# A change to a kernel

A Trainium2 kernel in raw Bass. Each change is traced through the code before it is run; then its result is given, and at the end why.

## The inputs

From the reference program:

~~~python
D_MODEL = 1024
BATCH = 1
SEQ = 256
DEPTH = 1
GRID_W = 64
CTX_LEN = 256
N_HEADS = 8
N_KV_HEADS = 2
HEAD_DIM = 128
ROPE_THETA = 10000.0
Q_BLOCK = 128
CONV_DIM = 512
CONV_WIDTH = 31
FFN_DIM = 2816
FFN_CONV_WIDTH = 3
EPS = 1e-6
Q_DIM = N_HEADS * HEAD_DIM
KV_DIM = N_KV_HEADS * HEAD_DIM
IN_DIM = Q_DIM + 2 * KV_DIM + 2 * CONV_DIM + 2 * D_MODEL
SPLITS = (Q_DIM, Q_DIM + KV_DIM, Q_DIM + 2 * KV_DIM, Q_DIM + 2 * KV_DIM + 2 * CONV_DIM)
CHUNK = 64
HEAD_DIM_2 = 64
H_SB = 8
H_CH = 8
W_SB = H_SB * HEAD_DIM_2
W_CH = H_CH * HEAD_DIM_2
MIX_WIDTH = W_SB + W_CH
LOOKBACK = 8
BAND = (LOOKBACK + 1) * CHUNK
REL_CLIP = 128
D_FF = 2816
PLE_DIM = 256
NEG_INF = -1e30
_drawn_inputs = setup_inputs
def setup_inputs(seed=0):
    out = dict(first_inputs(seed))
    for name, value in second_inputs(seed + 1).items():
        if name != "x":
            out[name + "_2"] = value
    return out
def setup_inputs(seed=0):
    import zlib
    import numpy as np
    out = dict(_drawn_inputs(seed))
    spreads = {}
    factors = {'ctx': 3.254,
     'norm1_g': 8.0,
     'q_norm_g': 8.0,
     'k_norm_g': 8.0,
     'conv_dw_b': 6.132,
     'conv_ln_g': 23.648,
     'conv_ln_b': 23.872,
     'norm2_g': 6.739,
     'ffn_dw_b': 8.0,
     'rel_bias_2': 7.431,
     'g_ffn2_pre_2': 2.803,
     'g_ffn2_post_2': 4.09,
     'g_ple_post_2': 3.073}
    for name, (base, spread) in spreads.items():
        noise = np.random.default_rng([zlib.crc32(name.encode()), seed]).standard_normal(out[name].shape)
        drawn = base * np.exp(spread * noise) if base else spread * noise
        out[name] = __import__('jax').numpy.asarray(drawn.astype(out[name].dtype))
    for name, factor in factors.items():
        out[name] = (out[name] * factor).astype(out[name].dtype)
    return out
~~~

## The kernel

This version passes the check below. Parts that the changes do not touch are left out, as marked.

~~~python
from contextlib import ExitStack
import numpy as np
import concourse.bass as bass
from concourse import mybir
P = 128
D = 1024
KD = D // P
T = 256
TT = T // P
HD = 128
NH = 8
NKV = 2
# ... lines 13 to 25 left out
SC = 3 * P
GH = 4
# ... lines 28 to 41 left out
C_ID, C_SEL, C_SUM, C_FIRST, C_TRI, C_NEG, C_AVG, C_COS, C_SIN, C_END = 0, 128, 136, 138, 138, 266, 394, 522, 778, 1160
MOD_BLOCKS = ("modA", "modB")
DOTS = ("scale2", "gate2")
MB, MW = 4, 512
# ... lines 46 to 70 left out
STAGES += [("qa", 2, 2), ("ka", 2, 2), ("va", 2, 2), ("vb", 2, 2), ("stick0", 0, 1), ("qb", 2, 2), ("kb0", 1, 1),
           ("stick1", 0, 1), ("kb1", 1, 1), ("band0", 0, 1), ("band1", 0, 1), ("band2", 0, 1), ("band3", 0, 1),
           ("wout2", 4, 4), ("up2", 22, 22), ("proj", 1, 0), ("down2", 11, 4), ("gate", 4, 4)]
# ... lines 74 to 86 left out
TP = 4
# ... lines 88 to 94 left out
SPLIT, ACC, BANK = {}, {}, []
_s = _free = 0
for _name, _nc, _na in STAGES:
    SPLIT[_name], ACC[_name] = _s, len(BANK)
# ... lines 99 to 131 left out
TOKEN_STAGES = ("kv", "wout", "down0", "down1", "va", "vb", "wout2", "down2", "gate")
# ... lines 133 to 181 left out
for _n, _name in enumerate(("down1", "wout2", "down2")):
    _freed(_name, "f_y", 4 * _n + 1)
for _n, _name in enumerate(("qa", "ka", "qb", "kb0")):
    _freed(_name, "qk2", 2 * _n + 1)
_freed("kb1", "qk2", 8)
_freed("va", "v2", 1)
_freed("vb", "v2", 3)
for _n in range(2):
    _freed(f"stick{_n}", "stick_o", _n + 1)
# ... lines 191 to 193 left out
for _name in ("wout", "down0", "down1", "wout2", "down2", "gate"):
    assert BANK[ACC[_name]] % 2 == 0, _name
for _first, _next in (("wout", "up0"), ("down0", "up1"), ("down1", "qa"), ("wout2", "up2")):
# ... lines 197 to 202 left out
def wide(w, r):
    return (w, r, 2, 0, D)
SOURCE = {"q": [wide("w_in", 2 * r) for r in range(4)],
# ... lines 206 to 215 left out
          "wout2": [wide("w_out_2", 2 * r) for r in range(4)],
# ... lines 217 to 222 left out
for _b, _name in enumerate(MOD_BLOCKS[1:]):
    for _k in range(KD):
        SOURCE[f"{_name}.{_k}"] = [("w_mod", _k, 1, (_b + 1) * MB * MW, MB * MW)]
for _b, _name in enumerate(DOTS):
    SOURCE[_name] = [("w_mod", 0, KD, (4 + _b) * D + 2 * P * _j, 2 * P) for _j in range(4)]
for _j in range(4):
    SOURCE[f"attnout{_j}"] = [square("w_attn_out", 256 * _j)]
for _n, (_gate, _up) in enumerate(((("w_up", 0), ("w_up", F)), (("w_ffn1_gate_2", 0), ("w_ffn1_up_2", 0)),
                                   (("w_ffn2_gate_2", 0), ("w_ffn2_up_2", 0)))):
    SOURCE[f"up{_n}"] = [square(w, c0 + 256 * _j) for _j in range(NPAIR) for w, c0 in (_gate, _up)]
for _n, _name in enumerate(("w_down", "w_ffn1_down_2", "w_ffn2_down_2")):
    SOURCE[f"down{_n}"] = [wide(_name, 2 * r) for r in range(11)]
SEMS = """hi_done lo_done mod_used mod_dot c_in c_sig c_row mod_row mod_ps chunk_used acc_ready const_in rest_in vec_in x_in0 x_in1 ctx_in p_in gain_in table_in
sct_zero silu_c moda_ps xt_in xt_act x0 q_used x0_hi x0_lo mod_out affine1 tables
ss_ready ri_ready xn_ready bt_act bt_dve xf_act xf_dve bx_hi bx_lo xt_ps shift_dve xhi xlo
q_ss v_done q_ri q_norm q_rot q_tps q_t
glu_sig conv_in conv_dve ln_c ln_sq ln_ve ln_r ln_diag ln_n ln_y ln_hi ln_lo
# ... lines 240 to 246 stand in the diff
    ctx = ExitStack()
    with ctx:
        def sb(name, shape, dt=F32, where=ctx):
            return where.enter_context(nc.sbuf_tensor(name, shape, dt))
        raw = [sb(f"raw{i}", [P, CH]) for i in range(NR)]
# ... lines 252 to 259 stand in the diff
        vt = sb("vt", [P, 3, P])
        sct = sb("sct", [P, KD, 32])
        modv = sb("modv", [P, 16, 2])
        mod2 = sb("mod2", [P, 32])
        gainA = sb("gainA", [P, 3, KD])
        small = sb("small", [P, 160])
        ss, ri = small[:, 0:2], small[:, 2:4]
        fss, fri = small[:, 4:6], small[:, 6:8]
        qss, qri = small[:, 8:40], small[:, 40:72]
        nmax, psum_, prec = small[:, 72:74], small[:, 74:76], small[:, 76:78]
        bmax, bsum, brec = small[:, 80:96], small[:, 96:112], small[:, 112:128]
        mss, mri = small[:, 128:132], small[:, 132:136]
        minus_half = small[:, 136:137]
        ssh, ssg = small[:, 144:146], small[:, 146:148]
        fss2 = small[:, 140:144]
# ... lines 275 to 281 stand in the diff
        ph1 = ExitStack()
        QT = sb("QT", [P, NH, T], F32, ph1)
        KT = sb("KT", [P, NKV, 2 * T], F32, ph1)
        V = sb("V", [P, 4, NKV * HD], F32, ph1)
        side_hi = sb("side_hi", [P, KD, T], F32R, ph1)
        side_lo = sb("side_lo", [P, KD, T], F32R, ph1)
        G = sb("G", [P, 16, T], F32, ph1)
        conv_x = sb("conv_x", [P, KC, T + 2 * PAD + 2], F32, ph1)
        cvt_hi = sb("cvt_hi", [P, KC, T], F32R, ph1)
        cvt_lo = sb("cvt_lo", [P, KC, T], F32R, ph1)
        rope = G[:, 8:13, :]
        ph1.close()
        bc = sb("bc", [P, 3, D])
        ph2 = ExitStack()
        hhi = sb("h_hi", [P, KF, T], F32R, ph2)
        hlo = sb("h_lo", [P, KF, T], F32R, ph2)
        phi = sb("p_hi", [P, 2, T], F32R, ph2)
        plo = sb("p_lo", [P, 2, T], F32R, ph2)
        ph2.close()
        ph3 = ExitStack()
        qk2t = [sb(f"qk2_{n}", [P, H2 // 2, T], F32, ph3) for n in ("qa", "ka", "qb", "kb")]
        v2t = [sb(f"v2_{n}", [P, TT, W2], F32, ph3) for n in "ab"]
        toe = sb("toe", [P, H2, SC], F32, ph3)
        MX = sb("MX", [P, TT, D], F32, ph3)
        ph3.close()
        acc = ctx.enter_context(nc.psum_tensor("acc", [P, 2 * NR, 512], F32))
        tp = acc[:, TP:TP + 4, :]
# ... lines 309 to 312 left out
        negtri = consts[:, C_TRI:C_TRI + P]
        negone = consts[:, C_NEG:C_NEG + P]
# ... lines 315 to 327 left out
        xn2 = XN[:, :, :].rearrange("p a b -> p (a b)")
# ... lines 329 to 346 left out
        conv = XN[:, 1, :].rearrange("p (k n) -> p k n", k=KC)
# ... lines 348 to 405 left out
        def _(pool):
# ... lines 407 to 460 left out
            def load_gain(name, slot):
                if gains[0]:
                    pool.wait_ge(s["fgain"], 16 * gains[0])
                pool.dma_start(bc[:, slot, :], bcast(a[name], D)).then_inc(s["fgain"], 16)
                gains[0] += 1
            pool.wait_ge(s["sc_ready"], TT * NH)
            pool.dma_start(bc[:, 1, :], bcast(a["c_row"], D)).then_inc(s["c_in"], 16)
# ... lines 468 to 497 left out
            sp4 = full2[:, 0:GH * SC].rearrange("p (h n) -> p h n", h=GH)
# ... lines 499 to 504 left out
            for g in range(2):
                pool.wait_ge(s["sp_raw"], GH * (g + 1))
                mask(sp4, s["sp_ready"])
                pool.wait_ge(s["a_raw"], GH * (g + 1))
# ... lines 509 to 518 left out
        def _(pe):
# ... lines 520 to 733 left out
            def rope_transposes(u):
# ... lines 735 to 738 left out
                for h in range(heads):
                    mm = pe.transpose(tp[:, u % 4, h * P:(h + 1) * P], half(FULL, 2 * (u % 2))[:, h * P:(h + 1) * P], ident)
# ... lines 741 to 763 left out
            def scores(h):
                for t in range(TT):
# ... lines 766 to 769 left out
                    pe.matmul(tp[:, t, :], QT[:, h, t * P:(t + 1) * P], KT[:, h // 4, :], start=True, stop=True)\
                        .then_inc(s["sc_ready"], 1)
            def prob_transposes(h):
                for t in range(TT):
# ... lines 774 to 776 left out
                    for k in range(4):
                        mm = pe.transpose(tp[:, 2 + t, k * P:(k + 1) * P], half(FULL, t)[:, k * P:(k + 1) * P], ident)
# ... lines 779 to 807 left out
            def ln_broadcast():
# ... lines 809 to 811 left out
                for t in range(TT):
                    mm = pe.matmul(accb(i)[:, t * P:(t + 1) * P], negone, half(XN, 0)[:, t * P:(t + 1) * P], start=True,
# ... lines 814 to 845 left out
            for j in range(4):
                tiles_stage(SPLIT[f"attnout{j}"], ACC[f"attnout{j}"], side_hi, side_lo)
                if j == 1:
                    pe.wait_ge(s["diag"], 1)
                    for b in range(2):
                        bank_free(ACC["g1b"] + b)
                        pe.matmul(accb(ACC["g1b"] + b), negone, half(XN, 2 + b), start=True, stop=True)\
# ... lines 853 to 880 left out
            def gate_transposes(t):
                pe.wait_ge(s["f_x"], 4 + t + 1)
                for k in range(KD):
                    mm = pe.transpose(tp[:, k // 2, (k % 2) * T + t * P:(k % 2) * T + (t + 1) * P],
# ... lines 885 to 900 left out
            def before_chunk(n, c):
                pe.wait_ge(s["h_lo"], NPAIR * n + c + 1)
                if n == 0 and c == 6:
                    pe.wait_ge(s["diag"], 2)
                    pe.wait_ge(s["up_sum"], NPAIR - 1)
                    for b in range(2):
                        pe.matmul(acc[:, 1 + b, :], negone, half(FULL, b), start=True, stop=True)\
# ... lines 908 to 915 left out
            sp4 = full2[:, 0:GH * SC].rearrange("p (h n) -> p h n", h=GH)
            def head2(which, h):
                return qk2t[which][HD2 * (h % 2):HD2 * (h % 2) + HD2, h // 2, :]
            def stick_scores(g):
                pe.wait_ge(s["qk2"], 4)
                if g:
                    pe.wait_ge(s["a_raw"], GH)
                for first in range(0, GH, 2):
                    for h in (first, first + 1):
                        q_, k_ = head2(0, g * GH + h), head2(1, g * GH + h)
                        pe.matmul(tp[:, h, 0:T], k_[:, 0:P], q_[:, :], start=True, stop=True, skip_group_check=True)
                    for h in (first, first + 1):
                        q_, k_ = head2(0, g * GH + h), head2(1, g * GH + h)
# ... lines 929 to 938 stand in the diff
                for h in range(GH):
                    w, v = at(h), vv[:, :, (h0 + h) * HD2:(h0 + h + 1) * HD2]
                    o = acc[:, BANK[i], :]
                    pe.matmul(o[:, h * HD2:(h + 1) * HD2], w[:, 0:P], v[:, 0, :], start=True, stop=True)
                    pe.matmul(o[:, T + h * HD2:T + (h + 1) * HD2], w[:, P:T], v[:, 0, :], start=True, stop=False)
                    mm = pe.matmul(o[:, T + h * HD2:T + (h + 1) * HD2], w[:, T:SC], v[:, 1, :], start=False,
                                   stop=True)
                return mm
            whole_pair("qa", 4)
            pe.wait_ge(s["p_in"], 16)
            pe.wait_ge(s["bx_lo"], 4 * EDGES[4] + 1)
            for t in range(TT):
                for k in range(2):
                    mm = pe.transpose(tp[:, 0, k * T + t * P:k * T + (t + 1) * P],
# ... lines 953 to 964 left out
            pe.wait_ge(s["v2"], TT)
            pe.wait_ge(s["a_ready"], 1)
            weigh_values(ACC["stick0"], lambda h: sp4[:, h, :], v2t[0], 0).then_inc(s["acc_ready"], 1)
# ... lines 968 to 971 left out
            pe.wait_ge(s["a_ready"], 2)
            weigh_values(ACC["stick1"], lambda h: sp4[:, h, :], v2t[0], GH).then_inc(s["acc_ready"], 1)
            bpt = xn2[:, 0:2 * SC].rearrange("p (b n) -> p b n", b=2)
            bt = xn2[:, 1024:1024 + 2 * SC].rearrange("p (b n) -> p b n", b=2)
            def band_scores(pair):
                pe.wait_ge(s["qk2"], 7 + pair // 2)
                if pair:
                    pe.wait_ge(s["b_z"], 4 * pair)
                for h in (2 * pair, 2 * pair + 1):
                    q_, k_ = head2(2, h), head2(3, h)
                    pe.matmul(tp[:, h % 2, 0:P], q_[:, 0:P], k_[:, 0:P], start=True, stop=True)
                for h in (2 * pair, 2 * pair + 1):
                    q_, k_ = head2(2, h), head2(3, h)
                    pe.matmul(tp[:, h % 2, P:SC], q_[:, P:T], k_[:, :], start=True, stop=True).then_inc(s["b_ps"], 1)
            def band_transposes(pair):
                for h in (2 * pair, 2 * pair + 1):
# ... lines 988 to 990 left out
                    for k in range(3):
                        mm = pe.transpose(tp[:, 2 + h % 2, k * P:(k + 1) * P], bpt[:, h % 2, k * P:(k + 1) * P], ident)
                    mm.then_inc(s["b_tps"], 1)
            def band_values(pair):
# ... lines 995 to 997 left out
                for h in (2 * pair, 2 * pair + 1):
# ... lines 999 to 1002 left out
                    mm = pe.matmul(o[:, P + at:P + at + HD2], w[:, T:SC], v[:, 1, :], start=False, stop=True)
                mm.then_inc(s["acc_ready"], 1)
            def mixed(c, t, order):
                w = [r[(SPLIT["wout2"] + c) % NR][:, :].rearrange("p (k n) -> p k n", k=2) for r in (whi, wlo)]
                for k, b in order:
                    i, kk = ACC["wout2"] + 2 * t + b, 2 * c + k
# ... lines 1009 to 1016 left out
            pe.wait_ge(s["v2"], 2 * TT)
# ... lines 1018 to 1022 left out
            chunk_ready(SPLIT["wout2"])
            x_ready(5, 1)
            for pair in range(H2 // 2):
                if pair == 2:
                    chunk_ready(SPLIT["wout2"] + 1)
# ... lines 1028 to 1039 left out
            for c in (2, 3):
                chunk_ready(SPLIT["wout2"] + c)
# ... lines 1042 to 1055 left out
            for k in range(2):
                for t in range(TT):
                    for b in range(2):
                        mm = product(tp[:, 2 * t + b, :], phi[:, k, t * P:(t + 1) * P], plo[:, k, t * P:(t + 1) * P],
# ... lines 1060 to 1088 left out
        def _(act):
            n_split = [0]
            def split(si_slot, raw_slot, landed_at, used):
# ... lines 1092 to 1094 left out
                act.copy(whi[si_slot][:, :], raw[raw_slot][:, :]).then_inc(s["hi_done"], 1)
            chunk_of = [c for c, (what, _) in enumerate(kind) if what == "lo_done"]
            def splits_to(n):
                while n_split[0] < min(n, N_SPLIT):
                    si = n_split[0]
                    c = chunk_of[si]
                    split(si % NR, c % NR, 16 * (c // NR + 1), USED[si - NR] if si >= NR else None)
                    n_split[0] += 1
            def bank_ready(i):
                act.wait_ge(s["acc_ready"], i + 1)
            def x_hi(n, gain, shift, dst, banks=range(4)):
                for b in banks:
                    act.wait_ge(s["xt_ps"], 4 * (0, 1, 5).index(n) + b + 1)
                    ps = acc[:, MIX_BANKS[b] if n == 5 else TP + b, :]
                    if gain is None:
                        ins = act.copy(dst[:, 2 * b:2 * b + 2, :], ps.rearrange("p (k n) -> p k n", k=2))
# ... lines 1111 to 1123 left out
            def edge_hi(n):
                for b in range(4):
                    act.wait_ge(s["xf_act" if b < 2 else "xf_dve"], 8 * EDGES[n] + 4 + 2 * (b % 2) + 2)
                    act.copy(xhi[:, 2 * b:2 * b + 2, :], FULL[:, 2 * b:2 * b + 2, :]).then_inc(s["bx_hi"], 1)
# ... lines 1128 to 1130 left out
            for t in range(TT):
                act.wait_ge(s[f"x_in{t}"], 16)
                act.activation(XN[:, t, :], X[:, t, :], ACT.Square, scale=float(D) ** -0.5,
# ... lines 1134 to 1141 left out
            def first_hi(b):
                act.wait_ge(s["x0"], 2 * b + 2)
                act.copy(xhi[:, 2 * b:2 * b + 2, :], FULL[:, 2 * b:2 * b + 2, :]).then_inc(s["x0_hi"], 1)
            def first_hi1(k):
                act.wait_ge(s["x0"], k + 1)
                act.copy(xhi[:, k, :], FULL[:, k, :]).then_inc(s["x0_hi"], 1)
            def xt_copy(b):
                act.wait_ge(s["xt_ps"], b + 1)
                act.copy(half(FULL, b), acc[:, b, :]).then_inc(s["xt_act"], 1)
# ... lines 1151 to 1186 left out
            def unit_squares(u, i, heads, v_tile):
# ... lines 1188 to 1190 left out
                if v_tile is not None:
                    act.copy(V[:, v_tile, :], accb(i)[:, NKV * HD:2 * NKV * HD]).then_inc(s["v_done"], 1)
                junk = half(XN, 3 if u < 4 else 1)
# ... lines 1194 to 1199 left out
            def unit_out(u):
                act.wait_ge(s["q_tps"], u + 1)
                if u < 4:
                    b, t = u // 2, u % 2
                    dst = QT[:, 4 * b:4 * b + 4, t * P:(t + 1) * P]
                    ps = tp[:, u % 4, :].rearrange("p (h n) -> p h n", h=4)
                else:
                    t = (u - 4 + 2) % 4
                    dst = KT[:, :, t * P:(t + 1) * P]
                    ps = tp[:, u % 4, 0:NKV * P].rearrange("p (h n) -> p h n", h=NKV)
                act.copy(dst, ps).then_inc(s["q_t"], 1)
# ... lines 1211 to 1213 left out
            for j in range(2):
# ... lines 1215 to 1219 left out
                act.activation(half(XN, j), accb(ACC["u"] + 2 * j + 1), ACT.Sigmoid)\
# ... lines 1221 to 1235 left out
            def pv_hi(h):
                bank_ready(ACC[f"pv{h}"])
                act.copy(side_hi[:, h, :], accb(ACC[f"pv{h}"])[:, 0:T]).then_inc(s["a_hi"], 1)
            def g_out(h):
                bank_ready(ACC[f"g{h}"])
                act.copy(G[:, 2 * h:2 * h + 2, :], accb(ACC[f"g{h}"]).rearrange("p (q n) -> p q n", q=2))\
                    .then_inc(s["g_raw"], 1)
            PT = FULL[:, 4:8, :]
            for h in range(NH):
                for t in range(TT):
# ... lines 1246 to 1248 left out
                    act.activation(half(FULL, t), tp[:, t, :], ACT.Exp, bias=nmax[:, t:t + 1],
# ... lines 1250 to 1259 left out
                for t in range(TT):
                    act.wait_ge(s["pt_ps"], TT * h + t + 1)
                    act.copy(PT[:, :, t * P:(t + 1) * P], tp[:, 2 + t, :].rearrange("p (k n) -> p k n", k=4))\
# ... lines 1263 to 1266 left out
                if h == 6:
# ... lines 1268 to 1273 left out
                    act.copy(cvt_hi[:, :, :], QT[:, 0:4, :]).then_inc(s["ln_hi"], 1)
# ... lines 1275 to 1280 left out
            act.activation(XN[:, 0, :], bc[:, 1, :], ACT.Sigmoid).then_inc(s["c_sig"], 1)
# ... lines 1282 to 1285 left out
            for j in range(4):
                splits_to(SPLIT["attnout0"] + 4 + j)
                act.wait_ge(s["mg_full"], j + 1)
                act.copy(xhi[:, 2 * j:2 * j + 2, :], FULL[:, 2 * j:2 * j + 2, :]).then_inc(s["mg_hi"], 1)
                if j == 1:
                    act.wait_ge(s["ln_lo"], 1)
                    for b in range(2):
                        bank_ready(ACC["g1b"] + b)
                        act.copy(bc[:, 0, b * 512:(b + 1) * 512], accb(ACC["g1b"] + b)).then_inc(s["g1b_done"], 1)
# ... lines 1295 to 1300 left out
            def ffn_up(n):
# ... lines 1302 to 1307 left out
                def pair(j, q, first, gate):
                    if n == 0:
                        for o in range(2):
                            w = 2 * j + o
                            act.activation(half(XN, q)[:, o * T:(o + 1) * T], gate[:, o * T:(o + 1) * T],
# ... lines 1313 to 1317 left out
                        act.activation(half(XN, 2 + q), half(XN, q), ACT.Gelu_apprx_tanh).then_inc(s["glu_act"], 1)
                    else:
                        act.activation(half(XN, 2 + q), gate, ACT.Silu).then_inc(s["glu_act"], 1)
# ... lines 1321 to 1325 left out
                    act.copy(hhi[:, bass.ds(2 * j, 2), :],
# ... lines 1327 to 1341 left out
            for b in range(2):
                act.wait_ge(s["g2b_ps"], b + 1)
                act.copy(bc[:, 1, b * 512:(b + 1) * 512], acc[:, 1 + b, :]).then_inc(s["g2b_done"], 1)
            splits_to(SPLIT["up1"])
            def final_square(t, b):
                act.wait_ge(s["res_x"], 4 + 2 * t + b + 1)
                act.activation(xs[:, 2 * t + b, :], X[:, t, b * 512:(b + 1) * 512], ACT.Square,
                               scale=float(D) ** -0.5, accum_out=fin4[:, 2 * t + b:2 * t + b + 1])\
# ... lines 1350 to 1362 left out
            def post(m, name, tiles=(0, 1), parts=None):
                for j in range(2 * tiles[0], 2 * tiles[-1] + 2) if parts is None else parts:
                    i = ACC[name] + j
                    bank_ready(i)
                    act.activation(half(XN, j), accb(i), ACT.Square, scale=float(D) ** -0.5,
# ... lines 1368 to 1376 left out
            def qk_out(w, name, tiles=range(2)):
                for n, j in enumerate(tiles):
                    bank_ready(ACC[name] + n)
                    act.activation(qk2t[w][:, 2 * j:2 * j + 2, :],
                                   accb(ACC[name] + n).rearrange("p (q n) -> p q n", q=2),
                                   ACT.Copy, scale=HD2 ** -0.5 if w % 2 == 0 else 1.0).then_inc(s["qk2"], 1)
            ez = xn2[:, 0:GH * SC].rearrange("p (h n) -> p h n", h=GH)
            sp4 = full2[:, 0:GH * SC].rearrange("p (h n) -> p h n", h=GH)
            def stick_ln(g):
                for h in range(GH):
                    act.wait_ge(s["z_ps"], GH * g + h + 1)
                    act.activation(ez[:, h, :], tp[:, h, 0:SC], ACT.Abs).then_inc(s["z_abs"], 1)
                act.wait_ge(s["z_abs"], GH * (g + 1))
                for h in range(GH):
                    act.activation(ez[:, h, :], ez[:, h, :], ACT.Exp, scale=-1.0).then_inc(s["z_exp"], 1)
# ... lines 1392 to 1397 stand in the diff
                    act.activation(sp4[:, h, :], tp[:, h, 0:SC], ACT.Exp).then_inc(s["a_raw"], 1)
            def v_out(n, name):
                for t in range(TT):
                    bank_ready(ACC[name] + t)
                    act.copy(v2t[n][:, t, :], accb(ACC[name] + t)).then_inc(s["v2"], 1)
            qk_out(0, "qa")
            splits_to(SPLIT["va"] + 1)
            act.wait_ge(s["p_ps"], 1)
            act.copy(phi[:, :, :], tp[:, 0, :].rearrange("p (k n) -> p k n", k=2)).then_inc(s["pt_hi"], 1)
            splits_to(SPLIT["va"] + 2)
            qk_out(1, "ka")
# ... lines 1409 to 1419 stand in the diff
            splits_to(SPLIT["wout2"] + 2)
            qk_out(3, "kb0", (0,))
            splits_to(SPLIT["wout2"] + 3)
            bz = full2[:, 0:2 * SC].rearrange("p (b n) -> p b n", b=2)
            bpt = xn2[:, 0:2 * SC].rearrange("p (b n) -> p b n", b=2)
            bt = xn2[:, 1024:1024 + 2 * SC].rearrange("p (b n) -> p b n", b=2)
            def band_exp(h):
                act.wait_ge(s["b_z"], 2 * (h + 1))
                if h >= 2:
                    act.wait_ge(s["b_tps"], h - 1)
                for t, (lo, hi) in enumerate(((0, P), (P, SC))):
# ... lines 1431 to 1438 left out
            for pair in range(H2 // 2):
                for h in (2 * pair, 2 * pair + 1):
# ... lines 1441 to 1443 left out
                    act.copy(bt[:, h % 2, :], tp[:, 2 + h % 2, 0:SC]).then_inc(s["b_t"], 1)
# ... lines 1445 to 1447 left out
            splits_to(SPLIT["wout2"] + 4)
            x_hi(5, vec("g_out_sb_2", 8), None, xhi, range(2, 4))
            post(1, "wout2", (0,))
            post(1, "wout2", (1,))
# ... lines 1452 to 1459 left out
            def gate_hi(t):
                for b in range(4):
                    act.wait_ge(s["xt_ps"], 4 * (3 + t) + b + 1)
                    act.copy(xhi[:, 2 * b:2 * b + 2, t * P:(t + 1) * P],
                             tp[:, b, :].rearrange("p (k n) -> p k n", k=2)[:, :, t * P:(t + 1) * P])\
# ... lines 1465 to 1469 left out
            for t in range(TT):
                for j in (2 * t, 2 * t + 1):
                    i = ACC["gate"] + j
                    bank_ready(i)
                    act.activation(half(XN, j), accb(i), ACT.Sigmoid).then_inc(s["gate_s"], 1)
                    act.wait_ge(s["e_y"], j + 1)
                    act.activation(MX[:, t, (j % 2) * 512:(j % 2 + 1) * 512], half(XN, j), ACT.Square,
                                   scale=float(D) ** -0.5, accum_out=fss2[:, j:j + 1]).then_inc(s["f_ss"], 1)
        @block.vector
        def _(dve):
# ... lines 1480 to 1485 left out
            def split(slot, raw_slot, n):
                dve.wait_ge(s["hi_done"], n)
                dve.tensor_tensor(wlo[slot][:, :], raw[raw_slot][:, :], whi[slot][:, :], ALU.subtract)\
                    .then_inc(s["lo_done"], 1)
            def splits_to(n):
                while n_split[0] < min(n, N_SPLIT):
                    si = n_split[0]
                    split(si % NR, chunk_of[si] % NR, si + 1)
                    n_split[0] += 1
            def split_half(h):
# ... lines 1496 to 1499 left out
                ins = dve.tensor_tensor(wlo[si % NR][:, at], raw[chunk_of[si] % NR][:, at], whi[si % NR][:, at],
                                        ALU.subtract)
# ... lines 1502 to 1506 left out
            def mean_square(t, source, out, sem):
                dve.tensor_tensor_reduce(XN[:, t, :], source[:, t, :], source[:, t, :], 1.0 / D, EPS, ALU.mult, ALU.add,
                                         out[:, t:t + 1]).then_inc(s[sem], 1)
            def scale_tokens(n, t, source):
                dve.wait_ge(s["ri_ready"], TT * n + t + 1)
                dve.tensor_scalar(XN[:, t, :], source[:, t, :], ri[:, t:t + 1], None, ALU.mult)\
# ... lines 1513 to 1517 left out
            def x_lo(n, gain, shift, dh, dl, banks=range(4)):
                for b in banks:
                    dve.wait_ge(s["xhi"], 4 * (1, 5).index(n) + b + 1)
                    ps = acc[:, MIX_BANKS[b] if n == 5 else TP + b, :]
                    if gain is None:
                        dve.tensor_tensor(dl[:, 2 * b:2 * b + 2, :], ps.rearrange("p (k n) -> p k n", k=2),
                                          dh[:, 2 * b:2 * b + 2, :], ALU.subtract).then_inc(s["xlo"], 1)
                        continue
                    dst = dl if shift is None else FULL
                    for k in (2 * b, 2 * b + 1):
                        ins = dve.scalar_tensor_tensor(dst[:, k, :], ps[:, (k % 2) * T:(k % 2 + 1) * T],
                                                       gain[:, k:k + 1], dh[:, k, :], ALU.mult, ALU.subtract)
# ... lines 1530 to 1547 left out
            def edge_lo(n):
                for b in range(4):
                    dve.wait_ge(s["bx_hi"], 4 * EDGES[n] + b + 1)
                    dve.tensor_tensor(xlo[:, 2 * b:2 * b + 2, :], FULL[:, 2 * b:2 * b + 2, :],
                                      xhi[:, 2 * b:2 * b + 2, :], ALU.subtract).then_inc(s["bx_lo"], 1)
            dve.memset(sct[:, :, :], 0.0).then_inc(s["sct_zero"], 1)
            def mod_row(block):
                bank_ready(MOD_ACC[block])
                dve.tensor_copy(modrow[:, :], accb(MOD_ACC[block])).then_inc(s["mod_row"], 1)
# ... lines 1557 to 1564 left out
            def mod_dots(name, j):
                c, done = POS[name, j], 8 * DOTS.index(name) + 2 * j
                dve.wait_ge(landed[c % NR], 16 * (c // NR + 1))
                for q in range(2):
# ... lines 1569 to 1571 left out
                    dve.tensor_tensor_reduce(XN[:, 0, :], raw[c % NR][:, q * D:(q + 1) * D], bc[:, 1, :], 1.0,
                                             vec("b_mod", 1, 16 + at), ALU.mult, ALU.add, mod2[:, at:at + 1])\
                        .then_inc(s["mod_dot"], 1)
            def first_row(k):
                dve.wait_ge(s["moda_ps"], k + 1)
                dve.tensor_copy(modrow[:, (k % 2) * T:(k % 2 + 1) * T], tp[:, k % 2, 0:T]).then_inc(s["mod_row"], 1)
            def first_out(k):
# ... lines 1579 to 1581 left out
                dve.tensor_tensor(by_part[:, :, k, :], bias[:, :, k, :].broadcast_to([P, 2, 2]),
                                  tp[:, 2, 4 * k:4 * k + 4].rearrange("p (q c) -> p q c", q=2), ALU.add)\
# ... lines 1584 to 1588 left out
            def first_lo(b):
                dve.wait_ge(s["x0_hi"], b + 1)
                dve.tensor_tensor(xlo[:, 2 * b:2 * b + 2, :], FULL[:, 2 * b:2 * b + 2, :], xhi[:, 2 * b:2 * b + 2, :],
                                  ALU.subtract).then_inc(s["x0_lo"], 1)
            def first_lo1(k):
                dve.wait_ge(s["x0_hi"], k)
                dve.tensor_tensor(xlo[:, k, :], FULL[:, k, :], xhi[:, k, :], ALU.subtract).then_inc(s["x0_lo"], 1)
# ... lines 1596 to 1713 left out
            for h in range(NH):
# ... lines 1715 to 1738 left out
                if h == 6:
                    dve.wait_ge(s["ln_r"], 1)
                    for t in range(TT):
                        ins = dve.tensor_scalar(half(XN, 0)[:, t * P:(t + 1) * P], ident, lnv[:, t:t + 1], -1.0,
# ... lines 1743 to 1759 left out
            dve.tensor_tensor(bc[:, 1, :], bc[:, 1, :], XN[:, 0, :], ALU.mult).then_inc(s["c_row"], 1)
# ... lines 1761 to 1764 left out
            diagonal(xn2[:, D:2 * D], 0)
# ... lines 1766 to 1770 left out
            for j in range(4):
# ... lines 1772 to 1782 left out
                dve.tensor_tensor(xlo[:, 2 * j:2 * j + 2, :], FULL[:, 2 * j:2 * j + 2, :], xhi[:, 2 * j:2 * j + 2, :],
                                  ALU.subtract).then_inc(s["mg_lo"], 1)
# ... lines 1785 to 1789 left out
            def residual(name, t, b, gate, first):
# ... lines 1791 to 1793 left out
                dve.tensor_tensor(XN[:, t, at], accb(i), bc[:, gate, at], ALU.mult).then_inc(s["res_y"], 1)
                dve.wait_ge(s["res_y"], n)
                dve.tensor_tensor(X[:, t, at], X[:, t, at], XN[:, t, at], ALU.add).then_inc(s["res_x"], 1)
                dve.wait_ge(s["res_x"], n)
            def half_square(t, b, junk, v, eps, part, sem, out, done):
                if b:
                    dve.wait_ge(s[sem], t + 1)
                    dve.tensor_tensor_reduce(junk, v, v, 1.0 / D, part[:, t:t + 1], ALU.mult, ALU.add,
                                             out[:, t:t + 1]).then_inc(s[done], 1)
                else:
                    dve.tensor_tensor_reduce(junk, v, v, 1.0 / D, eps, ALU.mult, ALU.add,
                                             part[:, t:t + 1]).then_inc(s[sem], 1)
            dve.wait_ge(s["g1b_done"], 2)
            for t in range(TT):
                for b in range(2):
                    residual("wout", t, b, 0, 0)
                    at = slice(b * 512, (b + 1) * 512)
                    half_square(t, b, XN[:, t, at], X[:, t, at], EPS, ssh, "ss_half", ss, "ss_ready")
# ... lines 1812 to 1821 left out
            def ffn_up(n):
# ... lines 1823 to 1826 left out
                def taps(j, q, gate):
                    for tap, (dst, sr) in enumerate((((1, T), (0, T - 1)), ((0, T - 1), (1, T)))):
                        for o in range(2):
# ... lines 1830 to 1833 left out
                            at = half(XN, q)[:, o * T + dst[0]:o * T + dst[1]]
# ... lines 1835 to 1838 left out
                def low_part(j, q):
                    dve.wait_ge(s["h_hi"], pairs + j + 1)
                    dve.tensor_tensor(hlo[:, bass.ds(2 * j, 2), :], half(FULL, q).rearrange("p (o n) -> p o n", o=2),
                                      hhi[:, bass.ds(2 * j, 2), :], ALU.subtract).then_inc(s["h_lo"], 1)
# ... lines 1843 to 1853 left out
                dve.tensor_tensor(half(FULL, 1), accb(i + 1), half(XN, 3), ALU.mult).then_inc(s["h_full"], 1)
                low_part(0, 1)
                with dve.Fori(0, 5) as m:
                    for q in range(2):
# ... lines 1858 to 1866 left out
                        dve.tensor_tensor(half(FULL, q), half(FULL, q), half(XN, 2 + q), ALU.mult)\
# ... lines 1868 to 1879 left out
            diagonal(full2[:, 0:D], 24)
# ... lines 1881 to 1883 left out
            def final_gain(t, b):
                at = slice(b * 512, (b + 1) * 512)
                dve.tensor_tensor(XN[:, t, at], X[:, t, at], bc[:, 2, at], ALU.mult).then_inc(s["fin_g"], 1)
                dve.wait_ge(s["fin_g"], 2 * t + b + 1)
                half_square(t, b, modrow[:, :], XN[:, t, at], 0.0, ssg, "fin_half2", ssg2, "fin_ss2")
            def final_scale(t):
# ... lines 1890 to 1893 left out
                scale_tokens(3, t, XN)
# ... lines 1895 to 1913 left out
            def post(m, name, t, gain, factor, meanwhile=None):
                dve.wait_ge(s["fgain"], 16 * (m + 2))
                for b in range(2):
                    i = ACC[name] + 2 * t + b
                    dve.wait_ge(s["f_ss"], 2 * TT * m + 2 * t + b + 1)
                    dve.scalar_tensor_tensor(XN[:, t, b * 512:(b + 1) * 512], accb(i), factor,
# ... lines 1920 to 1925 left out
                dve.scalar_tensor_tensor(X[:, t, :], XN[:, t, :], fri[:, t:t + 1], X[:, t, :], ALU.mult, ALU.add)\
# ... lines 1927 to 1934 left out
            dve.wait_ge(s["table_in"], 16)
            tin = MX[:, :, :].rearrange("p a b -> p (a b)").rearrange("p (h n) -> p h n", h=H2)
            chain(dve.memset(tin[0:64, :, 0:64], -1e30))
            for h in range(H2):
                dve.tensor_copy(toe[:, h, 0:P], tin[:, h, P - 1::-1])
                ins = dve.tensor_copy(toe[:, h, P:SC], tin[:, h, ::-1])
            chain(ins)
            ez = xn2[:, 0:GH * SC].rearrange("p (h n) -> p h n", h=GH)
            sp4 = full2[:, 0:GH * SC].rearrange("p (h n) -> p h n", h=GH)
            def stick_softplus(g):
                for h in range(GH):
# ... lines 1946 to 1951 stand in the diff
                for t in range(TT):
                    ins = dve.tensor_copy(MX[:, t, g * T:(g + 1) * T], acc[:, BANK[i], t * T:(t + 1) * T])
                ins.then_inc(s["stick_o"], 1)
                dve.wait_ge(s["stick_o"], g + 1)
            splits_to(SPLIT["va"] + 1)
            dve.wait_ge(s["pt_hi"], 1)
            dve.tensor_tensor(plo[:, :, :], tp[:, 0, :].rearrange("p (k n) -> p k n", k=2), phi[:, :, :], ALU.subtract)\
# ... lines 1959 to 1968 stand in the diff
            junk = full2[:, 1024:1024 + W2]
            def band_bias(pair):
                for h in (2 * pair, 2 * pair + 1):
                    dve.wait_ge(s["b_ps"], h + 1)
                    if h >= 2:
                        dve.wait_ge(s["b_exp"], h - 1)
                    for t, (lo, hi) in enumerate(((0, P), (P, SC))):
                        dve.tensor_tensor_reduce(bz[:, h % 2, lo:hi], toe[:, h, lo:hi], tp[:, h % 2, lo:hi], -1.0, 3e38,
                                                 ALU.add, ALU.min, bmax[:, 2 * h + t:2 * h + t + 1])\
                            .then_inc(s["b_z"], 1)
# ... lines 1979 to 2003 left out
            splits_to(SPLIT["wout2"] + 3)
# ... lines 2005 to 2017 left out
            for t in range(TT):
                at = MX[:, t, W2 + T:D]
# ... lines 2020 to 2023 left out
            splits_to(SPLIT["wout2"] + 4)
            x_lo(5, vec("g_out_sb_2", 8), None, xhi, xlo, range(2, 4))
            post(1, "wout2", 0, 1, 1.0)
            norm_tile(5, 0, "f_x", TT + 1)
            post(1, "wout2", 1, 1, 1.0, lambda: edge_x(6, 0, vec("g_ffn2_pre_2", 8)))
# ... lines 2029 to 2036 left out
            for q in range(4):
                dve.tensor_copy(half(FULL, q), tp[:, q, :]).then_inc(s["pw_done"], 1)
            splits_to(SPLIT["gate"] + 2)
            def gate_lo(t):
                for b in range(4):
                    dve.wait_ge(s["xhi"], 4 * (2 + t) + b + 1)
                    at = slice(t * P, (t + 1) * P)
                    dve.tensor_tensor(xlo[:, 2 * b:2 * b + 2, at],
                                      tp[:, b, :].rearrange("p (k n) -> p k n", k=2)[:, :, at],
                                      xhi[:, 2 * b:2 * b + 2, at], ALU.subtract).then_inc(s["xlo"], 1)
# ... lines 2047 to 2053 left out
            for j in range(2 * TT):
                t, at = j // 2, slice(j % 2 * 512, (j % 2 + 1) * 512)
                dve.wait_ge(s["gate_s"], j + 1)
                dve.tensor_tensor(half(XN, j), half(XN, j), half(FULL, j), ALU.mult).then_inc(s["e_y"], 1)
                dve.wait_ge(s["e_y"], j + 1)
                dve.tensor_tensor(half(FULL, j), half(XN, j), bc[:, 1, at], ALU.mult).then_inc(s["out_y"], 1)
# ... lines 2060 to 2098 left out
SHAPES = {"x": (T, D), "ctx": (T, D), "c": (D,), "c_ctx": (D,), "w_mod": (D, 6 * D), "b_mod": (6 * D,),
          "norm1_g": (D,), "w_in": (D, 4608), "q_norm_g": (HD,), "k_norm_g": (HD,), "w_attn_out": (D, D),
          "conv_dw_w": (TAPS, CD), "conv_dw_b": (CD,), "conv_ln_g": (CD,), "conv_ln_b": (CD,),
          "w_conv_out": (CD, D), "w_out": (D, D), "norm2_g": (D,), "w_up": (D, 2 * F), "ffn_dw_w": (3, F),
          "ffn_dw_b": (F,), "w_down": (F, D), "final_g": (D,), "p_2": (T, 256), "g_ffn1_pre_2": (D,),
          "g_ffn1_post_2": (D,), "w_ffn1_gate_2": (D, F), "w_ffn1_up_2": (D, F), "w_ffn1_down_2": (F, D),
          "g_mix_pre_2": (D,), "g_mix_post_2": (D,), "w_in_2": (D, 6 * W2), "g_out_sb_2": (W2,),
          "g_out_ch_2": (W2,), "w_out_2": (D, D), "g_ffn2_pre_2": (D,), "g_ffn2_post_2": (D,),
          "w_ffn2_gate_2": (D, F), "w_ffn2_up_2": (D, F), "w_ffn2_down_2": (F, D), "w_ple_proj_2": (256, D),
          "w_ple_gate_2": (D, D), "g_ple_post_2": (D,)}
def kernel(**inputs):
# ... lines 2110 to 2117 left out
    for c, (name, j) in enumerate(STREAM):
        w, r, k, c0, n = SOURCE[name][j]
        if name in DOTS:
            stream[c] = arrays[w][:, c0:c0 + n].T.reshape(2, P, D).transpose(1, 0, 2).reshape(P, CH)
            continue
        stream[c] = arrays[w][r * P:(r + k) * P, c0:c0 + n].reshape(k, P, n).transpose(1, 0, 2).reshape(P, CH)
    first = arrays["w_mod"][:, 0:2 * D].reshape(KD, P, 2, KD, P).transpose(3, 1, 0, 2, 4)
# ... lines 2125 to 2134 left out
    aps["out"] = nc.dram_tensor("out_0", (T, D), F32, kind="ExternalOutput").ap()
    build(nc, aps)
    r = run_bass_kernel_spmd(nc, [{f"in_{name}": v for name, v in arrays.items()}], core_ids=[0])
    return r.results[0]["out_0"].reshape(1, T, D)
~~~

## The check

Each version is built for the chip and then run in the instruction-level simulator with its race detector on. The run must end, and the outputs must be finite and agree with the reference within bounds. A version can fail by a data race, a semaphore race, a deadlock, NaN or inf, wrong values, a read of memory that it has not written, or a refusal by the build. The simulator fills memory that was never written with NaN and refuses most reads of bytes that still belong to an earlier tile.

## Change 1, to the kernel above

~~~diff
--- before.py
+++ after.py
@@ -240,7 +240,7 @@
 sc_ready nm_ready p_exp p_rec p_scaled pt_ps pt_done a_hi a_lo g_raw g_sig yb_done ya_done mg_full mg_hi mg_lo
 diag g1b_done g2b_ps g2b_done res_y res_x ss_half fin_half2 cv_act cv_dve glu_act g_sum up_sum h_full h_hi h_lo
 fin_sq fin_ss fin_ss2 fin_ri fin_g fin_x f_ss f_ri f_y f_x fgain
-qk2 v2 z_ps z_abs z_exp z_ln sp_raw sp_ready arg_ready a_raw a_ready stick_o
+qk2 v2 z_ps z_abs z_exp z_ln sp_raw sp_ready sp_hi sp_lo tri_r arg_ready a_raw a_ready stick_o
 b_ps b_z b_exp b_tps b_t band_o mx_ss mx_half mx_ri mx_scaled
 p_ps pt_hi pt_lo pw_done gate_s e_y out_y out_x dve_chain pool_chain out_done""".split()
 def build(nc, a):
@@ -252,8 +252,17 @@
         whi = [sb(f"whi{i}", [P, CH], F32R) for i in range(NR)]
         wlo = [sb(f"wlo{i}", [P, CH], F32R) for i in range(NR)]
         X = sb("X", [P, TT, D])
-        XN = sb("XN", [P, TT, D])
-        FULL = sb("FULL", [P, KD, T])
+        phx = ExitStack()
+        XN = sb("XN", [P, TT, D], F32, phx)
+        FULL = sb("FULL", [P, KD, T], F32, phx)
+        modrow = sb("modrow", [P, MW], F32, phx)
+        phx.close()
+        xn_r = sb("xn_r", [P, TT * D], F32R)
+        full_r = sb("full_r", [P, KD * T], F32R)
+        row_r = sb("row_r", [P, MW], F32R)
+        sp_hi = xn_r[:, 0:GH * SC].rearrange("p (h n) -> p h n", h=GH)
+        sp_lo = full_r[:, 0:GH * SC].rearrange("p (h n) -> p h n", h=GH)
+        tri_r, one_r = row_r[:, 0:P], row_r[:, P:2 * P]
         xs = sb("x_parts", [P, KD, 2 * T], F32R)
         xhi, xlo = xs[:, :, 0:T], xs[:, :, T:2 * T]
         consts = sb("consts", [P, C_END])
@@ -275,7 +284,6 @@
         mssh = small[:, 150:152]
         fin4, ssg2 = small[:, 152:156], small[:, 156:158]
         lnv = small[:, 138:140]
-        modrow = sb("modrow", [P, MW])
         ph0 = ExitStack()
         early = [sb(f"early{i}", [P, CH], F32, ph0) for i in range(4)]
         ph0.close()
@@ -929,10 +937,18 @@
                         pe.matmul(tp[:, h, T:SC], k_[:, P:T], q_[:, P:T], start=False, stop=True,
                                   skip_group_check=True).then_inc(s["z_ps"], 1)
             def stick_sums(g):
-                pe.wait_ge(s["sp_ready"], g + 1)
+                pe.wait_ge(s["tri_r"], 2)
                 for h in range(GH):
-                    pe.matmul(tp[:, h, 0:SC], negtri, sp4[:, h, :], start=False, stop=True, skip_group_check=True)
-                    pe.matmul(tp[:, h, P:T], negone, sp4[:, h, T:SC], start=False, stop=True,
+                    pe.wait_ge(s["sp_hi"], GH * g + h + 1)
+                    pe.matmul(tp[:, h, 0:SC], tri_r, sp_hi[:, h, :], start=False, stop=True,
+                              skip_group_check=True)
+                    pe.matmul(tp[:, h, P:T], one_r, sp_hi[:, h, T:SC], start=False, stop=True,
+                              skip_group_check=True)
+                for h in range(GH):
+                    pe.wait_ge(s["sp_lo"], GH * g + h + 1)
+                    pe.matmul(tp[:, h, 0:SC], tri_r, sp_lo[:, h, :], start=False, stop=True,
+                              skip_group_check=True)
+                    pe.matmul(tp[:, h, P:T], one_r, sp_lo[:, h, T:SC], start=False, stop=True,
                               skip_group_check=True).then_inc(s["arg_ready"], 1)
             def weigh_values(i, at, vv, h0):
                 bank_free(i)
@@ -1392,6 +1408,13 @@
                 act.wait_ge(s["z_exp"], GH * (g + 1))
                 for h in range(GH):
                     act.activation(ez[:, h, :], ez[:, h, :], ACT.Ln, bias=1.0).then_inc(s["z_ln"], 1)
+            def stick_hi(g):
+                if g == 0:
+                    act.copy(tri_r, negtri).then_inc(s["tri_r"], 1)
+                    act.copy(one_r, negone).then_inc(s["tri_r"], 1)
+                act.wait_ge(s["sp_ready"], g + 1)
+                for h in range(GH):
+                    act.copy(sp_hi[:, h, :], sp4[:, h, :]).then_inc(s["sp_hi"], 1)
             def stick_exp(g):
                 for h in range(GH):
                     act.wait_ge(s["arg_ready"], GH * g + h + 1)
@@ -1409,11 +1432,14 @@
             splits_to(SPLIT["vb"] + 2)
             stick_ln(0)
             v_out(0, "va")
+            stick_hi(0)
             splits_to(SPLIT["qb"] + 2)
             stick_exp(0)
             v_out(1, "vb")
             splits_to(SPLIT["kb0"] + 1)
             stick_ln(1)
+            splits_to(SPLIT["wout2"])
+            stick_hi(1)
             splits_to(SPLIT["wout2"] + 1)
             qk_out(2, "qb")
             stick_exp(1)
@@ -1946,6 +1972,11 @@
                     dve.wait_ge(s["z_ln"], GH * g + h + 1)
                     dve.scalar_tensor_tensor(sp4[:, h, :], tp[:, h, 0:SC], 0.0, ez[:, h, :], ALU.max, ALU.add)\
                         .then_inc(s["sp_raw"], 1)
+            def stick_lo(g):
+                for h in range(GH):
+                    dve.wait_ge(s["sp_hi"], GH * g + h + 1)
+                    dve.tensor_tensor(sp_lo[:, h, :], sp4[:, h, :], ez[:, h, :], ALU.subtract)\
+                        .then_inc(s["sp_lo"], 1)
             def stick_out(g):
                 i = ACC[f"stick{g}"]
                 bank_ready(i)
@@ -1959,10 +1990,12 @@
                 .then_inc(s["pt_lo"], 1)
             splits_to(SPLIT["vb"] + 2)
             stick_softplus(0)
+            stick_lo(0)
             splits_to(SPLIT["qb"] + 2)
             stick_out(0)
             splits_to(SPLIT["kb0"] + 1)
             stick_softplus(1)
+            stick_lo(1)
             splits_to(SPLIT["wout2"] + 2)
             stick_out(1)
             bz = full2[:, 0:2 * SC].rearrange("p (b n) -> p b n", b=2)
~~~

### Trace

1. Hunks in order.
   - SEMS gains `sp_hi`, `sp_lo`, `tri_r`.
   - `XN`, `FULL` and `modrow` move into `phx`, which is closed. `xn_r`, `full_r` and `row_r` (F32R) are then allocated, with views `sp_hi`, `sp_lo`, `tri_r` and `one_r`. The old `modrow` line goes.
   - PE `stick_sums` becomes a hi pass and a lo pass over tp banks 0..3.
   - ACT gains `stick_hi`, called after `v_out(0, "va")` and after a new `splits_to(SPLIT["wout2"])`.
   - DVE gains `stick_lo`, called after each `stick_softplus`.

2. Layout.
   - `XN` is 2·1024·4 = 8192 bytes per partition, `FULL` is 8·256·4 = 8192, and `modrow` is 2048.
   - `xn_r` has 2048 elements (8192 bytes), `full_r` 8192 and `row_r` 2048, in the same order from the same base.
   - The pairs therefore coincide, by the close-then-allocate pattern that `ph1` and `ph3` also use.
   - `modrow` only moves ahead of other tensors, so the sum and the `ph0` base stay the same and nothing grows.
   - `sp_hi` covers elements 0..1535 of `XN`, which are exactly `ez`. `sp_lo` covers 0..1535 of `FULL`, which are exactly `sp4`. `tri_r` and `one_r` are the first 256 words of `modrow`.

3. Does `stick_hi` write over live `ez`?
   - For g=0, DVE softplus reads `ez[h]` and increments `sp_raw` to 4. Pool waits for 4, masks `sp4` and raises `sp_ready` to 1.
   - ACT waits `sp_ready` ≥ 1 and copies `sp4[h]` into `sp_hi[h]`, so all four reads of `ez` are finished.
   - For g=1 the numbers are 8 and 2, and the same chain holds.

4. What does `stick_lo` read?
   - `dve.tensor_tensor(sp_lo[:, h, :], sp4[:, h, :], ez[:, h, :], ALU.subtract)` reads `ez`, whose bytes now hold the rounded high part.
   - The wait is `sp_hi` ≥ 4g+h+1: 1 for the first trip, 3 for h=2 of g=0, and 8 for the last. ACT increments once per h, eight in all, so the values agree.
   - The result is masked sp minus its high part, as intended. The name `ez` looks wrong at first, but the bytes are right.
   - The output coincides exactly with `sp4[h]`. `tensor_tensor` has no 2-port mode by the Trainium skill's VectorE page, so both streams advance element by element.
   - ACT's read of `sp4[h]` is complete before the overwrite, because its increment is attached to the copy.

5. PE reads.
   - `tri_r` ≥ 2 covers both constant copies.
   - The hi pass waits `sp_hi` 1..4, then 5..8. The lo pass waits `sp_lo` 1..4, then 5..8, and raises `arg_ready` to the same totals as before.
   - Both operands of each new matmul are F32R, each written by an instruction whose output is F32R. -1 and 0 survive the rounding. Width 384 stays within a bank's 512 columns.

6. PSUM accumulation.
   - In `stick_scores` the matmul over `0:T` has start=True and clears the bank's bits. The `T:SC` matmul overwrites and sets its own columns.
   - All the new matmuls use start=False and so add. The contribution is tri·(hi+lo) plus one·(hi+lo) in `P:T`, each once, which equals the old sum.
   - Bank conflict: the hi matmul into bank h begins after `sp_hi`, hence after the DVE's PSUM reads for all four heads (`sp_raw` = 4) and ACT's Abs reads. `stick_lo` touches no PSUM.
   - `stick_exp` reads bank h after `arg_ready` h. At that time PE writes only h+1 and above, in other banks.

7. Is `sp4[h]` overwritten by Exp while `sp_lo` is still needed?
   - ACT waits `arg_ready` 4g+h+1, which is attached to the last matmul that reads `sp_lo[h]`. Matmuls complete in order, so the `tri_r` matmul on the same slice is done too. Heads h+1 and above are separate bytes.
   - That chain also contains the DVE's write through `sp_lo`, so the two writes are ordered.

8. Is `sp_hi` of group 0 safe from `stick_ln(1)`?
   - ACT's Abs into `ez` waits `z_ps` ≥ 5. PE issues those scores after waiting `a_raw` ≥ 4, which needs `arg_ready` 4.
   - All hi and lo matmuls of group 0, and the DVE reads of `ez` behind them, are therefore complete.
   - `sp4` is written by softplus(1) only after `stick_out(0)`, whose `bank_ready` means that `weigh_values` has read the weights.

9. After group 1.
   - Band code writes `bpt` over `XN` 0..767 from ACT, after `stick_exp(1)`, so past `arg_ready` 8.
   - DVE writes `bz` over `FULL` after `stick_out(1)`, so past the value matmuls. Both are closed by those calls.

10. The `modrow` bytes.
   - The last printed use is the junk output in `final_gain`, a DVE write in the final norm of the first block. Its `fin_half2` or `fin_ss2` increment is followed by later DVE work that feeds the second block's matmuls.
   - ACT writes `tri_r` after `stick_ln(0)` and `v_out(0, "va")`, which rest on that work.
   - No printed line writes `modrow` between group 0 and group 1. Left-out lines could, but nothing printed suggests one.

11. Deadlock, group 0.
   - DVE order: splits to vb+2, softplus(0), `stick_lo(0)`, splits to qb+2. ACT order: `stick_ln(0)`, `v_out(0, "va")`, `stick_hi(0)`, splits to qb+2, `stick_exp(0)`.
   - `stick_lo(0)` needs `stick_hi(0)`, which needs `va` from PE. `va` needs splits up to va+2, and DVE has done vb+2 by then.
   - The new edge would close a cycle if PE issued `stick_sums(0)` before `va`. That call site is left out.
   - The stage order puts `va` and `vb` ahead of `stick0`. `vb` is also split on both engines before the sums, so either place after `va` works. `qb` follows `stick0` in the accumulator order, so PE cannot need its splits first.

12. Deadlock, group 1.
   - ACT: `stick_ln(1)`, then splits to wout2, which adds `kb1`'s chunk. With eight PSUM banks NR is 4, and that slot was last used by the second `vb` chunk, consumed by PE long before. The raw slot was likewise released by a low split already done.
   - Then `stick_hi(1)` waits `sp_ready` 2, from softplus(1), which needs `z_ln` of the already issued `stick_ln(1)`.
   - DVE's `stick_lo(1)` delays `kb1`'s low split, but `kb1` follows `stick1` in the stage order, and `kb0` is already split.
   - `qk_out(2, "qb")` still precedes `stick_exp(1)` and already came after `stick_ln(1)`, so nothing that the sums need waits on it.

13. Names and limits. Three more semaphores leave the named list under the 256 on the core, of which some are reserved. `ez` is defined in the DVE block before `stick_lo`, and `sp4` in ACT before `stick_hi`. Every new engine operand starts at partition 0 in SBUF.

14. Weighing. No printed line yields a fault. The riskiest new access is `stick_lo`'s in-place subtraction through two aliases; it is closed by `dve.wait_ge(s["sp_hi"], GH * g + h + 1)` with ACT's earlier wait on `sp_ready`. The remaining doubts are the unseen PE position of `stick_sums(0)` and unseen uses of `modrow`. The forecast is that the version passes.

Verdict before the run: it passes the check (chance of passing: 82 in 100).

### Result

The version read memory that it had not written, or went out of bounds.

~~~text
RuntimeError: Attempt to read data for sbuf tensor XN (id: 19) accessed memory that's potentially conflicting with
  - xn_r (line 250, 
~~~

## Trying a fix

The message says that a read through the SBUF tensor `XN`, id 19, touched bytes that may conflict with `xn_r`; line 250 belongs to `xn_r`, and the rest is cut. `phx` is closed before `xn_r` is allocated, so both start at one base, and `ez` and `sp_hi` both name elements 0 to 1535. ACT's `act.copy(sp_hi[:, h, :], sp4[:, h, :])` writes them through `xn_r`. The added `stick_lo` waits for that copy, then reads them as `ez[:, h, :]`, through `XN`: right bytes, wrong owner. Step 4 cleared this read by address alone. The repair must read the high part through its writer's tensor; an extra wait would not change the owner. `sp4` is still last written through `FULL` when read, and the PE uses the new names, so no other printed read slips.

~~~diff
--- before.py
+++ after.py
@@ -1976,5 +1976,5 @@
                 for h in range(GH):
                     dve.wait_ge(s["sp_hi"], GH * g + h + 1)
-                    dve.tensor_tensor(sp_lo[:, h, :], sp4[:, h, :], ez[:, h, :], ALU.subtract)\
+                    dve.tensor_tensor(sp_lo[:, h, :], sp4[:, h, :], sp_hi[:, h, :], ALU.subtract)\
                         .then_inc(s["sp_lo"], 1)
             def stick_out(g):
~~~

The subtraction now reads the rounded high part through `xn_r`, with the same bytes, wait and F32 minus F32R form as the weight splits. Group 1 rewrites `ez` through `XN` before reading it, and `stick_exp` rewrites `sp4` through `FULL` before the value matmuls. No count or space total moves. What remains is the in-place output through `full_r`, a left-out read of `modrow` or the scratch, or a hidden ordering fault; a pass is more likely. Chance of passing: 82 in 100.

The patched version passed the check.

The pass confirms that the operand's tensor name was the fault, and no second fault showed; the patched version was not run on a chip. The patch only quiets the check: `sp_hi[:, h, :]` names the same bytes that `ez[:, h, :]` named, so the subtraction does what it did before. It gives up nothing: both matmul passes, the waits and the counts stay. The doubts about left-out reads of `modrow` or the scratch did not come true in this run.

## Why change 1 failed

The deciding rule is the check's own: it "refuses most reads of bytes that still belong to an earlier tile", and ownership here goes by tensor name. Before the change no second tensor lay on the bytes of `XN`, and `stick_lo` did not exist.

By the code, only the checker objects: an operand is an address and an access pattern, those bytes already hold the rounded high part, and the `sp_hi` wait orders the read after ACT's write. No chip run is shown.

The trace in hindsight. Step 4 went wrong. It saw the operand `ez` and closed with "The name `ez` looks wrong at first, but the bytes are right", which assumes that equal addresses suffice under this check. Comparing the writer's tensor with the reader's would have shown the fault.

Step 13 asked only whether `ez` was defined, not which tensor owned its bytes. Step 14 ranked this access riskiest, yet closed it with waits, which order accesses but do not change the owner. Its sentence "No printed line yields a fault" is false: the subtraction is printed in the diff. Step 2's layout arithmetic holds: 8192, 8192 and 2048 bytes on each side. Its appeal to the phase pattern settles placement only, not reads through the old name. The pass of the patched version shows no second fault.

To carry over. When a change lays a second tensor over a live one's bytes, list for each read the tensor name of the last write to those bytes; in this simulator most reads under the other name are refused, even where address, data and semaphore order are right.
